# A change to a kernel

A Trainium2 kernel in raw Bass. Each change is traced through the code before it is run; then its result is given, and at the end why.

## The inputs

From the reference program:

~~~python
D_MODEL = 1024
BATCH = 1
SEQ = 512
DEPTH = 1
DEC_BATCH = 8
DEC_SEQ = 4
PAST_LEN = 4096
PAGE_SIZE = 128
RET_HEADS = 4
RET_QK_DIM = D_MODEL // 8
RET_V_DIM = D_MODEL // 4
RET_CHUNK = 128
RET_THETA = 10000.0
RET_QK = RET_HEADS * RET_QK_DIM
RET_V = RET_HEADS * RET_V_DIM
ATT_GROUPS = ((128, 1), (512, 4), (2048, 16))
N_GROUPS = 3
ATT_HEADS = 4
ATT_HEAD_DIM = 64
ROPE_DIM = ATT_HEAD_DIM // 4
ROPE_THETA = 500000.0
BAND_BLOCK = 128
ATT_W = N_GROUPS * ATT_HEADS * ATT_HEAD_DIM
ATT_OUT = ATT_HEADS * ATT_HEAD_DIM
D_FF = 2816
CONV_W = 3
EPS = 1e-6
IN_WIDTHS = (RET_QK, RET_QK, RET_V, RET_V, ATT_W, ATT_W, ATT_W, D_MODEL, D_MODEL)
D_IN = 2 * RET_QK + 2 * RET_V + 3 * ATT_W + 2 * D_MODEL
kernel_name = 'hybrid_retention_dilated_attn_convffn_step'
F32 = jnp.float32
_drawn_inputs = setup_inputs
def setup_inputs(seed: int = 0) -> dict:
    key = jax.random.key(seed)
    ks = jax.random.split(key, 24)
    nrm = jax.random.normal
    L = DEPTH
    def gain(k):
        return 1.0 + 0.02 * nrm(k, (L, D_MODEL), F32)
    def win_len(w):
        return min(w, PAST_LEN)
    return {
        'x_prompt': nrm(ks[0], (BATCH, SEQ, D_MODEL), F32),
        'x_sample': nrm(ks[1], (DEC_BATCH, DEC_SEQ, D_MODEL), F32),
        'cache_kv_g0': nrm(ks[2], (L, DEC_BATCH, win_len(ATT_GROUPS[0][0]), 2, ATT_HEADS, ATT_HEAD_DIM), F32),
        'cache_kv_g1': nrm(ks[3], (L, DEC_BATCH, win_len(ATT_GROUPS[1][0]), 2, ATT_HEADS, ATT_HEAD_DIM), F32),
        'cache_kv_g2': nrm(ks[4], (L, DEC_BATCH, win_len(ATT_GROUPS[2][0]), 2, ATT_HEADS, ATT_HEAD_DIM), F32),
        'state_ret': 0.5 * nrm(ks[5], (L, DEC_BATCH, RET_HEADS, RET_QK_DIM, RET_V_DIM), F32),
        'state_conv': nrm(ks[6], (L, DEC_BATCH, CONV_W - 1, 2 * D_FF), F32),
        'norm_mix_pre': gain(ks[7]),
        'w_in': nrm(ks[8], (L, D_MODEL, D_IN), F32) * D_MODEL ** -0.5,
        'w_branch_ret': nrm(ks[9], (L, RET_V, D_MODEL), F32) * RET_V ** -0.5,
        'w_branch_attn': nrm(ks[10], (L, ATT_OUT, D_MODEL), F32) * ATT_OUT ** -0.5,
        'w_out': nrm(ks[11], (L, D_MODEL, D_MODEL), F32) * D_MODEL ** -0.5,
        'norm_mix_post': gain(ks[12]),
        'norm_ffn_pre': gain(ks[13]),
        'w_ffn_up': nrm(ks[14], (L, D_MODEL, 2 * D_FF), F32) * D_MODEL ** -0.5,
        'conv_w': nrm(ks[15], (L, CONV_W, 2 * D_FF), F32) * CONV_W ** -0.5,
        'conv_b': 0.02 * nrm(ks[16], (L, 2 * D_FF), F32),
        'w_ffn_down': nrm(ks[17], (L, D_FF, D_MODEL), F32) * D_FF ** -0.5,
        'norm_ffn_post': gain(ks[18]),
    }
def setup_inputs(seed=0):
    import zlib
    import numpy as np
    out = dict(_drawn_inputs(seed))
    spreads = {}
    factors = {'norm_mix_post': 3.51, 'norm_ffn_pre': 2.754, 'conv_b': 3.427, 'norm_ffn_post': 5.004}
    for name, (base, spread) in spreads.items():
        noise = np.random.default_rng([zlib.crc32(name.encode()), seed]).standard_normal(out[name].shape)
        drawn = base * np.exp(spread * noise) if base else spread * noise
        out[name] = __import__('jax').numpy.asarray(drawn.astype(out[name].dtype))
    for name, factor in factors.items():
        out[name] = (out[name] * factor).astype(out[name].dtype)
    return out
~~~

## The kernel

This version passes the check below. Parts that the changes do not touch are left out, as marked.

~~~python
import itertools
import math
from contextlib import ExitStack
import numpy as np
import concourse.bass as bass
from concourse import mybir
D = 1024
KT = D // 128
SEQ = 512
NB = 8
DT = 4
TS = NB * DT
NTOK = SEQ + TS
HALF = NTOK // 2
TILES = 5
PAST = 4096
RH, DK, DV, CHUNK = 4, 128, 256, 128
# ... lines 18 to 20 left out
FT = DFF // 128
# ... lines 22 to 24 left out
S_RET, S_ATT, S_RG, S_GB, S_GA, S_BA = 0, 16, 34, 42, 58, 66
S_OUT = S_BA + 2
S_UP = S_OUT + 8
S_DN = S_UP + 2 * FT
NSLOT = S_DN + FT
BA_W = 256
BLOCKS = ([(S_RET + 4 * n, 4, 2, 512) for n in range(4)] + [(S_ATT + 4 * n, 4, 2, 512) for n in range(4)]
          + [(S_ATT + 16, 2, 4, 256)] + [(S_RG + 4 * n, 4, 2, 512) for n in range(2)]
          + [(S_OUT + 4 * n, 4, 2, 512) for n in range(2)] + [(S_DN + 11 * n, 11, 2, 512) for n in range(2)])
# ... lines 34 to 39 stand in the diff
def rows(i):
    return 128 if i < 4 else TS
def cols(i):
    return slice(128 * i, 128 * i + rows(i))
def band_blocks(qb):
    return range(max(qb - 1, 0), qb + 1)
# ... lines 46 to 54 left out
def psum_uses():
    order = []
    for i in range(TILES):
        for half in range(2):
            order.append((("x", i, half), 5 + (2 * i + half) % 3))
    turned = lambda b: [(("t", b, i), 5 + i % 3) for i in range(TILES)]
    order += turned(BLK_RQ) + turned(BLK_RK)
    for c in range(4):
        order.append((("S", c), 5))
        if c == 0:
            order.append((("Ss",), 6))
# ... lines 66 to 72 left out
    for n in range(1, 9):
        order += [(("pt", n - 1, e), 6 + e) for e in range(2)]
        if n < 8:
            order += [(("s", n, e), 4 + e) for e in range(2)]
            order.append((("o", n - 1), 4))
    order += [(("st",), 4), (("sn",), 5), (("o", 7), 4), (("sp",), 6), (("spn",), 4), (("sv",), 7), (("so",), 5)]
    order += [(("ba", n, half), 5 + (2 * n + half) % 3) for n in range(KT) for half in range(2)]
    order.append((("os",), 5))
    for p, i in enumerate(NORM_ORDER):
        for half in range(2):
            order.append((("h2", i, half), 5 + (2 * p + half) % 3))
    order += [(("cv", j), 5 + j % 3) for j in range(2 * FT // 4)]
    seen, out = {}, {}
    for key, bank in order:
# ... lines 87 to 91 left out
SPLIT_NO = {k: n for n, k in enumerate(SPLIT_KEYS)}
# ... lines 93 to 159 left out
def build_layer(nc, a, o):
    F, R = mybir.dt.float32, mybir.dt.float32r
# ... lines 162 to 166 left out
    T1h = sb("T1h", 0, [128, KT, NTOK], R)
    T1l = sb("T1l", 4352, [128, KT, NTOK], R)
    T1s = sb("T1s", 8704, [128, KT, TS])
# ... lines 170 to 184 left out
    ss_n, rt_n, rs_n = (col(90 + 15 * k, 15) for k in range(3))
# ... lines 186 to 188 left out
    X = (STAT + 144 + 7) // 8 * 8
# ... lines 190 to 262 left out
    xo = sb("xo", X, [128, TILES, D])
# ... lines 264 to 286 left out
    fo = sb("fo", 0, [128, TILES, D])
    gfin = sb("gfin", 5120, [128, D])
# ... lines 289 to 300 left out
    P = [ctx.enter_context(nc.psum_tensor(f"bank{n}", [128, 512], F)) for n in range(8)]
    def sem(name):
        return ctx.enter_context(nc.semaphore(name))
    w_raw = [sem(f"w_raw{n}") for n in range(2)]
    w_hi, w_lo, w_used, w_seen = sem("w_hi"), sem("w_lo"), sem("w_used"), sem("w_seen")
    b_full = sem("b_full")
# ... lines 307 to 315 left out
    g2_in, gfin_in, cvs_in = sem("g2_in"), sem("gfin_in"), sem("cvs_in")
    act_step, dve_step, pool_step = sem("act_step"), sem("dve_step"), sem("pool_step")
# ... lines 318 to 337 left out
    s_max, s_exp, o_row, os_hi, os_lo = (sem(n) for n in ("s_max", "s_exp", "o_row", "os_hi", "os_lo"))
    branch_done = sem("branch_done")
    mix_sum, mix_hi, mix_lo = sem("mix_sum"), sem("mix_hi"), sem("mix_lo")
    n_sq, n_rt, x2_ready, h_ready = sem("n_sq"), sem("n_rt"), sem("x2_ready"), sem("h_ready")
    u_evac = [sem(f"u_evac{n}") for n in range(2)]
    conv_done, tail_done, head_ready, conv_tap = sem("conv_done"), sem("tail_done"), sem("head_ready"), sem("conv_tap")
# ... lines 344 to 350 stand in the diff
        bank, n = USES[key]
        eng.wait_ge(bank_free[bank], n + 1)
    def filled(eng, key):
        bank, n = USES[key]
        eng.wait_ge(bank_full[bank], n + 1)
        return P[bank]
# ... lines 357 to 372 left out
    def _(sp):
        def load_x(i):
            sp.dma_start(xin[0:rows(i), i, :], a["x_prompt"][0, 128 * i:128 * i + 128, :] if i < 4 else
                         a["x_sample"].rearrange("b t d -> (b t) d")).then_inc(x_in[i], 16)
        load_x(0)
        sp.dma_start(gpre[:], a["norm_mix_pre"].broadcast_to([128, D])).then_inc(gpre_in, 16)
        sp.dma_start(ca_t[:, 0:128], a["tables"][:, 0:128]).then_inc(ident_in, 16)
        load_x(1)
        sp.dma_start(wraw[:, 0, :], w_dram[0]).then_inc(w_raw[0], 16)
# ... lines 382 to 384 left out
        sp.dma_start(wraw[:, 1, :], w_dram[1]).then_inc(w_raw[1], 16)
        sp.dma_start(ca_t[:, 128:CA_N], a["tables"][:, 128:CA_N]).then_inc(ca_in, 16)
        sp.dma_start(cr_t[:], a["tables_ret"]).then_inc(cr_in, 16)
        sp.dma_start(convp[:], a["conv_params"]).then_inc(convp_in, 16)
        def load(slot):
            for j in range(2):
                sp.wait_ge(w_lo, slot + (j - 1))
                sp.wait_ge(w_seen, slot + (j - 1))
                src = w_dram[bass.ds(slot + j, 1)].rearrange("a p n -> p (a n)")
                sp.dma_start(wraw[:, j, :], src).then_inc(w_raw[j], 16)
        def move(g, b, piece, pieces):
# ... lines 396 to 399 left out
            sp.dma_start(cut(o[f"s_kv_g{g}"], 0), cut(kv_dram[g], DT * 512)).then_inc(windows_moved, 16)
        def load_beside_moves(first, b0):
            with sp.Fori(0, NB // 2) as it:
# ... lines 403 to 412 left out
        with sp.Fori(0, (S_UP + 2 - 42) // 2) as it:
            load(it * 2 + 42)
        load_beside_moves(S_UP + 2, NB // 2)
        with sp.Fori(0, (NSLOT - S_UP - 42) // 2) as it:
            load(it * 2 + (S_UP + 42))
        sp.wait_ge(k_out, 16 * (NG + 2))
        sp.wait_ge(av_out, 16 * (NG + 1))
        for g in range(NG):
            W = GROUPS[g][0]
            for which in range(2):
                sp.dma_start(o[f"s_kv_g{g}"][0, :, W - DT:W, which].rearrange("b t h d -> b t (h d)"),
# ... lines 424 to 435 stand in the diff
        def step(ins):
            steps[0] += 1
            ins.then_inc(pool_step, 1)
            pool.wait_ge(pool_step, steps[0])
        nc.gpsimd.memset(ss_r[:], 1.0).then_inc(cleared, 1)
        nc.gpsimd.memset(eps[:], EPS).then_inc(cleared, 1)
        nc.gpsimd.memset(vs[:], 0.0).then_inc(cleared, 1)
        nc.gpsimd.memset(qm[:], 0.0).then_inc(cleared, 1)
        for j in range(2):
            pool.wait_ge(w_hi, j + 1)
            nc.gpsimd.tensor_tensor(wlo[:, j, :], wraw[:, j, :], whi[:, j, :].bitcast(F), ALU.subtract).then_inc(w_lo, 1)
# ... lines 447 to 453 left out
        def store_prompt(which, g, prompt, signal):
            order = "(p n) h d -> p n (h d)" if which and g else "(n p) h d -> p n (h d)"
            dst = o[f"p_kv_g{g}"][0, 0, :, which].rearrange(order, p=128)
            pool.dma_start(dst, prompt[:, 4 - min(GROUPS[g][0], SEQ) // 128:4]).then_inc(signal, 16)
        pool.wait_ge(w_used, 2)
# ... lines 459 to 463 left out
        for c in range(4):
            if c:
                filled(pool, ("U", c - 1, 1))
            nc.gpsimd.tensor_tensor(kd[:].rearrange("p (h d) -> p h d", h=RH),
                                    RBk[:, c, :].rearrange("p (h d) -> p h d", h=RH),
                                    crv("kdec").unsqueeze(2).broadcast_to([128, RH, 128]), ALU.mult
# ... lines 470 to 472 left out
            step(nc.gpsimd.tensor_tensor(ks[0:TS], RBk[0:TS, 4, 128 * c:128 * c + 128],
                                         crv("kdecs")[0:TS, c:c + 1].broadcast_to([TS, 128]), ALU.mult))
            nc.gpsimd.tensor_copy(ks3[0:TS], ks[0:TS])
            step(nc.gpsimd.tensor_copy(ks3[TS:2 * TS], ks[0:TS]))
            step(nc.gpsimd.tensor_tensor(ks3[2 * TS:3 * TS], ks[0:TS], ks3[0:TS].bitcast(F), ALU.subtract))
            nc.gpsimd.tensor_tensor(km[0:3 * TS], ks3[0:3 * TS].bitcast(F).unsqueeze(1).broadcast_to([3 * TS, NB, 128]),
                                    crv("kown")[0:3 * TS].unsqueeze(2).broadcast_to([3 * TS, NB, 128]), ALU.mult
# ... lines 480 to 525 left out
        step(nc.gpsimd.memset(qbd[:], 0.0))
        for g in range(NG):
            for hp in range(2):
                for par in range(2):
                    dst = qbd[64 * par:64 * par + 64, g, hp, :].rearrange("p (n h) -> p n h", h=4)[:, :, 2 * hp + par]
                    last = nc.gpsimd.tensor_copy(dst, aqT[64 * par:64 * par + 64, 2 * g + hp, SEQ:NTOK])
        last.then_inc(qbd_ready, 1)
        pool.wait_ge(av_out, 16 * (NG + 1))
        pool.wait_ge(w_used, S_GA)
# ... lines 535 to 556 left out
        for i in range(TILES):
            r = rows(i)
# ... lines 559 to 562 left out
        pool.wait_ge(w_used, S_UP)
# ... lines 564 to 566 left out
        step(nc.gpsimd.memset(ub[:, :, :, 0:2], 0.0))
# ... lines 568 to 578 left out
                    nc.gpsimd.tensor_copy(cvt[:, bass.ds(tile * 18, 2)], ub[:, q, j, SEQ:SEQ + 2])
                    nc.gpsimd.tensor_copy(cvt[:, bass.ds(tile * 18 + 2, 16)].rearrange("p (b t) -> p b t", t=2),
                                          u_s[:, :, 4:6]).then_inc(tail_done, 1)
        for j in range(2 * FT // 4):
            emptied(pool, ("cv", j))
            pool.dma_start(o["p_conv"][0, 0, :, 512 * j:512 * j + 512], cvrow[0:2, j % 2, :]).then_inc(cv_out[j % 2], 16)
# ... lines 585 to 595 stand in the diff
        for n in range(2):
            pool.wait_ge(cv_out[n], 32 * (6 - n))
    @block.scalar
    def _(act):
        steps = [0]
        def step(ins):
            steps[0] += 1
            ins.then_inc(act_step, 1)
            act.wait_ge(act_step, steps[0])
        def w_split(s):
            act.wait_ge(w_raw[s % 2], 16 * (s // 2 + 1))
            if S_OUT <= s <= S_OUT + 4:
                act.wait_ge(w_used, S_BA)
            elif s in (S_OUT + 5, S_UP):
                act.wait_ge(w_used, S_BA + (1 if s == S_UP else 2))
            elif s in (S_OUT + 6, S_OUT + 7):
                act.wait_ge(mix_sum, KT)
            elif s >= 2:
                act.wait_ge(w_used, s - 1)
            nc.scalar.activation(w_halves(s)[0], wraw[:, s % 2, :], ACT.Copy).then_inc(w_hi, 1)
        def split_evac(key, Th, Ts, k0, i):
            b = filled(act, key)
            n = rows(i)
            src = b[:, 0:4 * n].rearrange("p (k n) -> p k n", k=4)
            c = cols(i) if key[0] != "h2" else HEAD_COLS[i]
            ins = nc.scalar.activation(Th[:, k0:k0 + 4, c], src, ACT.Copy)
            if i == 4 and Ts is not None:
                ins = nc.scalar.activation(Ts[:, k0:k0 + 4, :], src, ACT.Copy)
            ins.then_inc(split_hi, 1)
        def tile_end(bi, i):
            if i == 3:
                act.wait_ge(w_used, sum(BLOCKS[bi][:2]))
            else:
                act.wait_ge(b_full, 4 * bi + (2, 3, 4, 0, 1)[i])
        def sample_rows(b, width, dst, scales):
            quarter = width // 4
            ends, at_ = [], 0
            for w, scale in scales:
                at_ += w
                ends.append((at_, scale))
            for j in range(4):
                scale = next(s for end, s in ends if quarter * (j + 1) <= end)
                ins = nc.scalar.activation(dst[:, quarter * j:quarter * j + quarter], b[32 * j:32 * j + TS, 0:quarter],
                                           ACT.Copy, scale=scale)
            return ins
        def evac_block(bi, dst, sample_dst, scales):
            tile_end(bi, 4)
            sample_rows(P[4], BLOCKS[bi][3], sample_dst, scales).then_inc(b_free[4], 1)
            for i in range(4):
                tile_end(bi, i)
                at_ = 0
                for w, scale in scales:
                    ins = nc.scalar.activation(dst(i)[:, at_:at_ + w], P[i][:, at_:at_ + w], ACT.Copy, scale=scale)
                    at_ += w
                ins.then_inc(b_free[i], 1)
        def turn_evac(bi):
            for i in range(TILES):
                b = filled(act, ("t", bi, i))
                n = rows(i)
                src = b[:, 0:4 * n].rearrange("p (k n) -> p k n", k=4)
                if bi == BLK_RQ:
                    parts = ((qT, 0, 0, 4),)
                elif bi == BLK_RK:
                    parts = ((kT, 0, 0, 4),)
                elif bi == BLK_AQ:
                    parts = ((aqT, 0, 0, 4),)
                elif bi == BLK_AQK:
                    parts = ((aqT, 4, 0, 2), (akT, 0, 2, 2))
                else:
                    parts = ((akT, 2, 0, 4),)
                for dst, d0, s0, k in parts:
                    to, of = dst[:, d0:d0 + k, cols(i)], src[:, s0:s0 + k, :]
                    if dst is aqT and i < 4:
# ... lines 669 to 672 left out
        def half_squares(first_bi, x, junk_, base):
            for i in range(TILES):
                r = rows(i)
                if base + i:
                    act.wait_ge(half_sq, base + i)
                act.wait_ge(b_free[i], first_bi + 1)
                nc.scalar.activation(junk_[0:r, 0:512], x[0:r, i, 0:512], ACT.Square, accum_out=ss_h[0:r, i:i + 1]
                                     ).then_inc(half_sq, 1)
            act.wait_ge(half_sq, base + TILES)
# ... lines 682 to 688 stand in the diff
                    src = P[i][:, :]
                else:
                    act.wait_ge(b_free[4], bi + 1)
# ... lines 692 to 703 stand in the diff
                nc.scalar.activation(junk[0:r], xin[0:r, i, :], ACT.Square, accum_out=ss_x[0:r, i:i + 1]).then_inc(x_sq, 1)
# ... lines 705 to 715 stand in the diff
            BLK_RV: (lambda i: vt[:, i, 0:512], ((512, 1.0),)),
            BLK_RV + 1: (lambda i: vt[:, i, 512:1024], ((512, 1.0),)),
            BLK_AQ: (lambda i: RBq[:, i, :], ((512, HD ** -0.5),)),
            BLK_AQK: (lambda i: RBq[:, i, :], ((256, HD ** -0.5), (256, 1.0))),
            BLK_AK: (lambda i: RBq[:, i, :], ((512, 1.0),)),
# ... lines 721 to 755 left out
        for bi in range(BLK_RG):
            first, n = BLOCKS[bi][:2]
            for s in range(n - 1):
                w_split(first + s + 2)
# ... lines 760 to 776 left out
            dst, scales = dests[bi]
            evac_block(bi, dst, sample_dst[bi], scales)
            w_split(first + n + 1)
# ... lines 780 to 784 left out
        for g in range(2):
            bi = BLK_RG + g
            first, n = BLOCKS[bi][:2]
            for s in range(n - 1):
                w_split(first + s + 2)
# ... lines 790 to 795 left out
            sample_rows(P[4], 512, tmp_s[0:TS, :], ((512, 1.0),)).then_inc(b_free[4], 1)
            for j in range(TILES):
                if j == 0:
                    act.wait_ge(b_free[4], bi + 1)
                    dst, src = etmp[0:TS, 0, :], tmp_s[0:TS, :]
                else:
                    tile_end(bi, j - 1)
                    dst, src = etmp[:, j % 2, :], P[j - 1][:, :]
                if j >= 2:
                    act.wait_ge(r_ready, 5 * g + j - 1)
                nc.scalar.activation(dst, src, ACT.Tanh, scale=0.5).then_inc(e_ready, 1)
# ... lines 807 to 830 left out
        for s in range(16):
# ... lines 832 to 842 left out
            if s % 2 == 0:
                act.wait_ge(w_used, S_GB + s + 1)
# ... lines 845 to 847 left out
                nc.scalar.activation(gexp[:, HALF:NTOK], P[1][:, 0:HALF], ACT.Tanh, scale=0.5).then_inc(a_free[0], 1)
# ... lines 849 to 851 left out
        def sample_turned():
# ... lines 853 to 857 left out
            for g in range(2):
                src = b[:, 128 * (g + 1):128 * (g + 2)].rearrange("p (q j h) -> p q j h", q=4, j=8)
                dst = pad1[:, g, :].rearrange("p (q r) -> p q r", q=4)
# ... lines 861 to 873 left out
        for n in range(KT):
# ... lines 875 to 879 left out
            act.wait_ge(w_used, S_GA + n + 1)
            p = n % 2
            nc.scalar.activation(sga[:, n, 0:HALF], P[2 * p][:, 0:HALF], ACT.Tanh, scale=0.5)
            nc.scalar.activation(sga[:, n, HALF:NTOK], P[2 * p + 1][:, 0:HALF], ACT.Tanh, scale=0.5).then_inc(a_free[p], 1)
# ... lines 884 to 895 left out
        def out_evac(i):
            tile_end(BLK_OUT, i)
            nc.scalar.activation(xo[:, i, 0:512], P[i][:, :], ACT.Copy).then_inc(b_free[i], 1)
        def half_square(i):
            r = rows(i)
            act.wait_ge(b_free[i], BLK_OUT + 1)
            nc.scalar.activation(njunk[0:r, 0:512], xo[0:r, i, 0:512], ACT.Square, accum_out=ss_h[0:r, i:i + 1]
                                 ).then_inc(half_sq, 1)
        w_split(S_OUT + 4)
        tile_end(BLK_OUT, 4)
        sample_rows(P[4], 512, xo[0:TS, 4, 0:512], ((512, 1.0),)).then_inc(b_free[4], 1)
# ... lines 907 to 913 left out
        act.wait_ge(half_sq, 1)
        half_square(0)
        w_split(S_OUT + 7)
        for i in (1, 2, 3):
            act.wait_ge(half_sq, i + 1)
            half_square(i)
        act.wait_ge(half_sq, TILES)
# ... lines 921 to 924 left out
        def mixed_root(p):
# ... lines 926 to 930 left out
            else:
                b = filled(act, ("os",))
                sample_rows(b, 512, xo[0:TS, 4, 512:1024], ((512, 1.0),)).then_inc(b_free[4], 1)
# ... lines 934 to 941 left out
        def hidden_root(p):
# ... lines 943 to 945 left out
            nc.scalar.activation(njunk[0:r], xo[0:r, i, :], ACT.Square, accum_out=ss_n[0:r, 5 + i:6 + i]).then_inc(n_sq, 1)
# ... lines 947 to 968 left out
        def columns(at, n, j):
            q, t1 = n % 2, 2 * n + j + 1
            act.wait_ge(w_used, at * 2 + (S_UP + t1))
# ... lines 972 to 976 left out
            nc.scalar.activation(ub[:, q, j, 258:2 + SEQ], P[2 * j + 1][:, 0:256], ACT.Copy).then_inc(u_evac[j], 1)
# ... lines 978 to 1008 left out
        first, n = BLOCKS[BLK_DN][:2]
        for s in range(2 * n):
            if s == n - 1:
                evac_block(BLK_DN, lambda i: fo[:, i, 0:512], fo[0:TS, 4, 0:512], ((512, 1.0),))
            if s == n:
                half_squares(BLK_DN, fo, fjunk, TILES)
            if s == 2 * n - 1:
                tile_end(BLK_DN + 1, 4)
                sample_rows(P[4], 512, fo[0:TS, 4, 512:1024], ((512, 1.0),)).then_inc(b_free[4], 1)
            if first + s + 2 < NSLOT:
                w_split(first + s + 2)
        roots(BLK_DN + 1, fo, fjunk, 10, y_sq, y_rt)
    @block.tensor
    def _(pe):
        mm = nc.tensor.matmul
        def open_bank(key):
# ... lines 1025 to 1027 left out
            return P[bank], bank_full[bank]
        def turn(key, srcs, n, m=128):
            b, full = open_bank(key)
            for k, src in enumerate(srcs):
                last = nc.tensor.transpose(b[0:m, k * n:(k + 1) * n], src, ident[0:n, 0:n])
            last.then_inc(full, 1)
        def b_block(bi, Th, Tl, Ts, between=None, ready=None, operand=None, tail=1, ahead=0):
            first, n, per, w = BLOCKS[bi]
            quarter = w // 4
            def part(i, k, slot, kk):
                st, sp_ = k == 0, k == n * per - 1
                if k == 0:
                    if ready:
                        ready(i)
                    if bi:
                        pe.wait_ge(b_free[i], bi)
                Wh, Wl = whi[:, slot % 2, kk * w:(kk + 1) * w], wlo[:, slot % 2, kk * w:(kk + 1) * w]
                xh, xl = Th(k, cols(i)), Tl(k, cols(i))
                one = mm(P[i][:, 0:w], xh, Wh, start=st, stop=False)
                mm(P[i][:, 0:w], xh, Wl, start=False, stop=False)
                return one, mm(P[i][:, 0:w], xl, Wh, start=False, stop=sp_)
            def sample_part(s):
                slot = first + s
                pe.wait_ge(w_raw[slot % 2], 16 * (slot // 2 + 1))
                if operand:
                    operand(s * per + per - 1)
# ... lines 1054 to 1059 left out
                for kk in range(per):
                    k = s * per + kk
                    for j in range(4):
                        at_ = kk * w + quarter * j
                        made.append(mm(P[4][32 * j:32 * j + TS, 0:quarter], Ts(k), wraw[:, slot % 2, at_:at_ + quarter],
                                       start=k == 0, stop=k == n * per - 1))
                return made
            K = []
            for s in range(n):
                slot = first + s
                late = s == 0 and ready
                pair = range(s, min(s + 2, n)) if s % 2 == 0 else ()
                if not late:
                    for both in pair:
# ... lines 1074 to 1088 stand in the diff
                            last.then_inc(b_full, 1)
                else:
                    for k in K:
                        for i in tiles:
                            one, last = part(i, *k)
                            ones.append(one)
                if late:
                    made = [one for both in pair for one in sample_part(both)]
                    made[0].then_inc(w_used, 1)
                    made[-1].then_inc(w_seen, len(pair))
                else:
                    if pair:
                        ones[0].then_inc(w_seen, len(pair) + (ahead if s + 2 >= n else 0))
                    last.then_inc(w_used, tail if s == n - 1 else 1)
                K = []
                if between:
                    between(s)
        def a_tile(slot, Th, Tl, kt, banks, mid=None, w0=0):
            for half in range(2):
                if half and mid:
                    mid()
                dst = P[banks + half][:, 0:HALF]
                c = slice(HALF * half, HALF * half + HALF)
                for k in range(kt):
                    cut = slice(w0 + 128 * k, w0 + 128 * k + 128)
                    Wh, Wl = whi[:, slot % 2, cut], wlo[:, slot % 2, cut]
                    mm(dst, Wh, Th[:, k, c], start=k == 0, stop=False)
                    mm(dst, Wh, Tl[:, k, c], start=False, stop=False)
                    last = mm(dst, Wl, Th[:, k, c], start=False, stop=k == kt - 1)
            return last
        pe.wait_ge(ident_in, 16)
        def turn_wide(key, src, i, par):
            for half in range(2):
                turn((key, i, half), [src[0:rows(i), par, 128 * k:128 * k + 128] for k in range(4 * half, 4 * half + 4)],
                     rows(i))
# ... lines 1124 to 1126 left out
        T1 = (lambda k, c: T1h[:, k, c], lambda k, c: T1l[:, k, c], lambda k: T1s[:, k, :])
        T1_by_class = (lambda k, c: T1h[:, k, c.start // 128:SEQ:4], lambda k, c: T1l[:, k, c.start // 128:SEQ:4], T1[2])
        def turn_block(bi):
            src = RBk if bi == BLK_RK else RBq
            for i in range(TILES):
                pe.wait_ge(rope_done, 5 * ROPE_BLOCKS.index(bi) + i + 1)
                turn(("t", bi, i), [src[0:rows(i), i, 128 * k:128 * k + 128] for k in range(4)], rows(i))
# ... lines 1134 to 1146 left out
        def outputs(c):
# ... lines 1148 to 1151 left out
            for j in range(2):
                b, full = open_bank(("O", c, j))
                for e in range(2):
                    h = 2 * j + e
                    dst = b[:, DV * e:DV * e + DV]
                    last = mm(dst, PT[:, h, :], vt[:, c, DV * h:DV * h + DV], start=True, stop=c == 0)
                    if c:
                        last = mm(dst, qd[:, h, :], state[:, h, :], start=False, stop=True)
# ... lines 1160 to 1220 left out
        def att_scores(n):
# ... lines 1222 to 1224 left out
            for g in (1, 2):
                for r in range(4):
                    for e in range(2):
                        half = slice(64 * e, 64 * e + 64)
# ... lines 1229 to 1232 left out
            for e in range(2):
                half = slice(64 * e, 64 * e + 64)
# ... lines 1235 to 1271 left out
        for s in range(16):
            slot, n = S_GB + s, s // 2
# ... lines 1274 to 1293 left out
            pe.wait_ge(w_lo, slot + 1)
            if n:
                pe.wait_ge(a_free[s % 2], n)
            if s % 2 == 0:
                a_tile(slot, T1h, T1l, KT, 0, middle).then_inc(w_used, 1)
            else:
                a_tile(slot, rTh, rTl, KT, 2, middle).then_inc(w_used, 1)
# ... lines 1301 to 1343 left out
        for n in range(KT):
# ... lines 1345 to 1348 left out
            pe.wait_ge(w_lo, S_GA + n + 1)
            pe.wait_ge(a_free[n % 2], 8 + n // 2)
            a_tile(S_GA + n, T1h, T1l, KT, 2 * (n % 2)).then_inc(w_used, 1)
# ... lines 1352 to 1361 left out
        def branch(n):
            slot, w0 = S_BA + n // 4, BA_W * (n % 4)
            pe.wait_ge(w_lo, slot + 1)
            for half in range(2):
                b, full = open_bank(("ba", n, half))
                dst = b[:, 0:HALF]
# ... lines 1368 to 1375 left out
        def branch_slot_done(n):
            emptied(pe, ("ba", n, 1))
            pe.sem_inc(w_used, 1)
        def out_sample(bi, s, b):
            first, n, per, w = BLOCKS[bi]
            slot, quarter = first + s, w // 4
            pe.wait_ge(w_raw[slot % 2], 16 * (slot // 2 + 1))
# ... lines 1383 to 1389 left out
        def out_tile(bi, i, s, seen=0, full=False):
            first, n, per, w = BLOCKS[bi]
            hi, lo = w_halves(first + s)
            for kk in range(per):
# ... lines 1394 to 1398 left out
                if full and kk == 0:
                    one.then_inc(b_full, 1)
# ... lines 1401 to 1409 left out
        def out_step(s):
            pe.wait_ge(mix_lo, 2 * s + 2)
            last = out_sample(BLK_OUT, s, P[4])
            last.then_inc(b_full if s == 3 else w_seen, 1)
            if s == 3:
                second_sample(0)
            pe.wait_ge(w_lo, S_OUT + s + 1)
            for i in range(4):
# ... lines 1418 to 1420 left out
                if s == 3:
                    if i < 3:
                        last.then_inc(b_full, 1)
                    else:
                        last.then_inc(w_used, 4)
# ... lines 1426 to 1444 left out
        def out_rows(p, turned):
            i = NORM_ORDER[p]
            pe.wait_ge(b_free[i], BLK_OUT + 1)
            for s in range(4):
                if p == 1:
                    pe.wait_ge(w_lo, S_OUT + 4 + s + 1)
# ... lines 1451 to 1455 left out
            if i == 3:
                last.then_inc(w_used, 4)
            else:
                last.then_inc(b_full, 1)
# ... lines 1460 to 1463 left out
        def up_half(j, half):
            at_, width = UP_HALVES[half]
            dst = P[2 * j + half][:, 0:width]
# ... lines 1467 to 1481 left out
        pe.wait_ge(w_lo, S_UP + 1)
# ... lines 1483 to 1486 left out
        pe.wait_ge(w_lo, S_UP + 2)
# ... lines 1488 to 1494 left out
        up_half(0, 1).then_inc(w_used, 1)
        up_half(1, 1).then_inc(w_used, 1)
        def up_pair(at, n):
            for j in range(2):
                pe.wait_ge(w_lo, at * 2 + (S_UP + 2 * n + j + 1))
                pe.wait_ge(u_evac[j], at + (n + 1))
                up_half(j, 0)
                up_half(j, 1).then_inc(w_used, 1)
# ... lines 1503 to 1519 left out
        b_block(BLK_DN, lambda k, c: fh[:, k, c], lambda k, c: fl[:, k, c], lambda k: fs[:, k, :], between=conv_tail,
                operand=lambda k: pe.wait_ge(f_lo, k + 2))
        b_block(BLK_DN + 1, lambda k, c: fh[:, k, c], lambda k, c: fl[:, k, c], lambda k: fs[:, k, :], tail=2)
    @block.vector
    def _(dve):
        v = nc.vector
        steps = [0]
        def step(ins):
            steps[0] += 1
            ins.then_inc(dve_step, 1)
            dve.wait_ge(dve_step, steps[0])
        def w_split(s):
            dve.wait_ge(w_hi, s + 1)
            hi, lo = w_halves(s)
            v.tensor_tensor(lo, wraw[:, s % 2, :], hi.bitcast(F), ALU.subtract).then_inc(w_lo, 1)
        def split_evac(key, Th, Tl, k0, i):
            b = filled(dve, key)
            n = rows(i)
            dve.wait_ge(split_hi, SPLIT_NO[key] + 1)
            src = b[:, 0:4 * n].rearrange("p (k n) -> p k n", k=4)
            c = cols(i) if key[0] != "h2" else HEAD_COLS[i]
            hi = Th[:, k0:k0 + 4, c].bitcast(F)
            v.tensor_tensor(Tl[:, k0:k0 + 4, c], src, hi, ALU.subtract).then_inc(bank_free[USES[key][0]], 1)
        def norm_scale(out, x, root, rs, gain):
            step(v.reciprocal(rs, root))
            return v.scalar_tensor_tensor(out, x, rs, gain, ALU.mult, ALU.mult)
        rope_tiles = [0]
        def rope(bi):
            buf = RBk if bi == BLK_RK else RBq
            for i in range(TILES):
                r = rows(i)
# ... lines 1551 to 1554 left out
                if bi in (BLK_RQ, BLK_RK):
# ... lines 1556 to 1559 left out
                    v.tensor_tensor(ropet[0:r, 0, :].rearrange("p (k d) -> p k d", k=8),
                                    buf[0:r, i, :].rearrange("p (k d) -> p k d", k=8), cos, ALU.mult)
                    for side in range(2):
                        last = v.tensor_tensor(tn[:, :, side, :], x[:, :, 1 - side, :],
                                               sin[:, side, :].unsqueeze(1).broadcast_to([r, RH, 64]), ALU.mult)
                    step(last)
                    v.tensor_tensor(buf[0:r, i, :], ropet[0:r, 0, :], ropet[0:r, 1, :], ALU.add).then_inc(rope_done, 1)
                else:
# ... lines 1568 to 1570 left out
                    cos = cav("acos", TILES)[0:r, i, :].unsqueeze(1).broadcast_to([r, 8, 16])
                    sin = cav("asin", TILES)[0:r, i, :]
                    v.tensor_tensor(tc, x, cos, ALU.mult)
                    for side in range(2):
                        last = v.tensor_tensor(tn[:, :, 8 * side:8 * side + 8], x[:, :, 8 - 8 * side:16 - 8 * side],
                                               sin[:, 8 * side:8 * side + 8].unsqueeze(1).broadcast_to([r, 8, 8]), ALU.mult)
# ... lines 1577 to 1592 stand in the diff
        dve.wait_ge(cleared, 4)
        def decayed(c):
            key = ("S", c)
            b = filled(dve, key)
            if c:
                filled(dve, ("O", c - 1, 1))
                v.tensor_tensor(qd[:], qT[:, :, cols(c)], crv("qdec", RH), ALU.mult).then_inc(qd_ready, 1)
            v.tensor_tensor(PT[:], b[:, :].rearrange("p (h n) -> p h n", h=RH), crv("decT", RH), ALU.mult
                            ).then_inc(bank_free[USES[key][0]], 1)
            if c == 0:
                b = filled(dve, ("Ss",))
                v.tensor_tensor(PTs[0:TS], b[0:TS, 0:128].rearrange("p (h n) -> p h n", h=RH), crv("decTs", RH)[0:TS], ALU.mult
# ... lines 1605 to 1607 left out
        def state_update(c, j):
            key = ("U", c, j)
            b = filled(dve, key)
            for e in range(2):
# ... lines 1612 to 1615 left out
                else:
                    ins = v.scalar_tensor_tensor(state[:, h, :], state[:, h, :], GAMMA_CHUNK[h], src, ALU.mult, ALU.add)
            ins.then_inc(bank_free[USES[key][0]], 1)
        def sample_queries(h):
            if h >= 2:
                filled(dve, ("Os", h - 2))
            dst = bass.AP(qm, (h % 2) * 256, [[512, 128], [36, NB], [1, DT]])
            v.tensor_tensor(dst, qT[:, h, SEQ:NTOK].rearrange("p (b t) -> p b t", t=DT),
                            crv("qdecs", RH)[:, h, :].rearrange("p (b t) -> p b t", t=DT), ALU.mult).then_inc(qm_ready, 1)
# ... lines 1625 to 1627 left out
        def new_sample_states(h):
            for p in range(4):
                key = ("Us", h, p)
                b = filled(dve, key)
                v.scalar_tensor_tensor(S0[:, p], S0[:, p], GAMMA_STEP[h], b[:, :].rearrange("p (e n) -> p e n", e=2),
                                       ALU.mult, ALU.add).then_inc(bank_free[USES[key][0]], 1)
            if h + 2 < RH:
                sample_queries(h + 2)
        for bi in range(BLK_RG):
            first, n = BLOCKS[bi][:2]
            for s in range(n - 1):
                w_split(first + s + 2)
# ... lines 1640 to 1646 left out
            w_split(first + n + 1)
# ... lines 1648 to 1651 left out
            if bi == BLK_AV2:
                dve.wait_ge(rt_ready, 1)
                step(v.reciprocal(rs_r[:], rt_r[:]))
                step(v.tensor_scalar(rs_r[:], rs_r[:], 0.5, None, ALU.mult))
        def gate_tile(g, j):
            dve.wait_ge(e_ready, 5 * g + j + 1)
            if j:
                i = j - 1
                t, out, r = etmp[:, j % 2, :], vt[:, i, :], 128
                v.scalar_tensor_tensor(t, t, 1.0, P[i][:, :], ALU.add, ALU.mult).then_inc(b_free[i], 1)
                dve.wait_ge(b_free[i], BLK_RG + g + 1)
            else:
                i = 4
                t, out, r = etmp[0:TS, 0, :], vs[0:TS, :], TS
                step(v.scalar_tensor_tensor(t, t, 1.0, tmp_s[0:TS, :], ALU.add, ALU.mult))
# ... lines 1667 to 1673 left out
        def sample_piece():
# ... lines 1675 to 1682 left out
            v.tensor_reduce(sTk[:, g, 16 * b + 4 * t:16 * b + 4 * t + 8], prod[:].rearrange("p (k d) -> p k d", d=HD), AX.X,
                            ALU.add).then_inc(s_step, 1)
# ... lines 1685 to 1698 left out
        def score_max(n):
# ... lines 1700 to 1703 left out
            for e in range(2):
# ... lines 1705 to 1710 left out
                v.tensor_scalar(nm[:, e:e + 1], mx[:, e, 0:1], -1.0, None, ALU.mult).then_inc(maxed, 1)
        def normalise(n):
            w = score_width(n // 2)
            for e in range(2):
                dve.wait_ge(exped, 2 * n + e + 1)
                step(v.reciprocal(rden[:, e:e + 1], den[:, e:e + 1]))
                v.tensor_scalar(sc[:, e, 0:w], sc[:, e, 0:w], rden[:, e:e + 1], None, ALU.mult).then_inc(probs, 1)
# ... lines 1718 to 1729 left out
        for s in range(16):
# ... lines 1731 to 1741 left out
            if s % 2:
                dve.wait_ge(w_used, S_GB + s + 1)
# ... lines 1744 to 1747 left out
        def sample_softmax():
# ... lines 1749 to 1756 left out
            v.tensor_scalar(nm[:, 0:1], rden[:, 0:1], -1.0, None, ALU.mult).then_inc(s_max, 1)
            dve.wait_ge(s_exp, 1)
            step(v.reciprocal(rden[:, 1:2], den[:, 0:1]))
            v.tensor_scalar(srow[:], srow[:], rden[:, 1:2], None, ALU.mult).then_inc(s_probs, 1)
        def sample_own_head():
            b = filled(dve, ("sv",))
            v.tensor_tensor(osel[:], b[:, 0:256].rearrange("p (h d) -> p h d", h=AH),
                            cav("hsel").unsqueeze(2).broadcast_to([128, AH, HD]), ALU.mult).then_inc(bank_free[7], 1)
            emptied(dve, ("sv",))
            v.tensor_reduce(orow[:], osel[:].rearrange("p h d -> p d h"), AX.X, ALU.add).then_inc(o_row, 1)
# ... lines 1767 to 1780 left out
        def branch_gated(n):
# ... lines 1782 to 1791 left out
            v.tensor_tensor(mtmp[:, n % 3, :], mtmp[:, n % 3, :], mixr[:, n, :], ALU.add).then_inc(mix_sum, 1)
# ... lines 1793 to 1799 left out
        def half_means(count):
            dve.wait_ge(half_sq, count)
            v.tensor_scalar(ss_h[:, 0:4], ss_h[:, 0:4], 1.0 / D, EPS, ALU.mult, ALU.add)
            v.tensor_scalar(ss_h[0:TS, 4:5], ss_h[0:TS, 4:5], 1.0 / D, EPS, ALU.mult, ALU.add).then_inc(half_bias, 1)
        def scaled(out, x, i, at_, gain, signal):
            r = rows(i)
            rs = rs_n[0:r, at_ + i:at_ + i + 1]
            step(v.reciprocal(rs, rt_n[0:r, at_ + i:at_ + i + 1]))
            src = P[i][:, :] if i < 4 else x[0:r, 4, 512:1024]
            ins = v.scalar_tensor_tensor(out[0:r, 512:1024], src, rs, gain[0:r, 512:1024], ALU.mult, ALU.mult)
            if i < 4:
                ins.then_inc(b_free[i], 1)
            v.scalar_tensor_tensor(out[0:r, 0:512], x[0:r, i, 0:512], rs, gain[0:r, 0:512], ALU.mult, ALU.mult
                                   ).then_inc(signal, 1)
# ... lines 1814 to 1818 left out
        def mixed(p):
# ... lines 1820 to 1822 left out
            scaled(tmpn[:, p % 2, :], xo, i, 0, gpost, x_scaled)
            dve.wait_ge(x_again[i], 16)
            dve.wait_ge(x_scaled, p + 1)
            v.tensor_tensor(xo[0:r, i, :], tmpn[0:r, p % 2, :], xr[0:r, i, :], ALU.add).then_inc(x2_ready, 1)
        def hidden(p):
            i = NORM_ORDER[p]
            r = rows(i)
# ... lines 1830 to 1832 left out
            norm_scale(hn[0:r, p % 2, :], xo[0:r, i, :], rt_n[0:r, 5 + i:6 + i], rs_n[0:r, 5 + i:6 + i], gffn[0:r]
                       ).then_inc(h_ready, 1)
        def hidden_lo(p):
            for half in range(2):
                split_evac(("h2", NORM_ORDER[p], half), T1h, T1l, 4 * half, NORM_ORDER[p])
# ... lines 1838 to 1849 left out
        w_split(S_UP + 1)
# ... lines 1851 to 1856 left out
        with dve.Fori(0, up_loop) as it:
            for q in range(2):
                for j in range(2):
                    t1 = 2 * q + j + 1
                    dve.wait_ge(w_hi, it * 4 + (S_UP + t1 + 2))
                    v.tensor_tensor(wlo[:, j, :], wraw[:, j, :], whi[:, j, :].bitcast(F), ALU.subtract).then_inc(w_lo, 1)
# ... lines 1863 to 1869 left out
                    v.tensor_scalar(cb[:, j, 0:CW], ub[:, q, j, 2:UW], tap(2), tap(3), ALU.mult, ALU.add).then_inc(conv_tap, 1)
                    dve.wait_ge(conv_tap, it * 8 + (2 * t1 - 1))
                    v.scalar_tensor_tensor(cb[:, j, 0:CW], ub[:, q, j, 1:UW - 1], tap(1), cb[:, j, 0:CW], ALU.mult, ALU.add
                                           ).then_inc(conv_tap, 1)
                    dve.wait_ge(conv_tap, it * 8 + 2 * t1)
                    v.scalar_tensor_tensor(cb[:, j, 0:CW], ub[:, q, j, 0:UW - 2], tap(0), cb[:, j, 0:CW], ALU.mult, ALU.add
# ... lines 1876 to 1879 left out
                v.tensor_tensor(cb[:, 0, 0:CW], cb[:, 0, 0:CW], cb[:, 1, 0:CW], ALU.mult).then_inc(f_done, 1)
# ... lines 1881 to 1892 left out
            v.tensor_copy(cvrow[0:18, j % 2, :], b[0:18, :]).then_inc(bank_free[USES[key][0]], 1)
        first, n = BLOCKS[BLK_DN][:2]
        for s in range(2 * n):
            if s == 2 * n - 1:
                half_means(2 * TILES)
            if first + s + 2 < NSLOT:
# ... lines 1899 to 1912 stand in the diff
_OUTS = (("y_prompt", (1, SEQ, D)), ("y_sample", (NB, DT, D)),
         ("p_kv_g0", (1, 1, 128, 2, AH, HD)), ("p_kv_g1", (1, 1, 512, 2, AH, HD)), ("p_kv_g2", (1, 1, 512, 2, AH, HD)),
         ("p_ret", (1, 1, RH, DK, DV)), ("p_conv", (1, 1, 2, 2 * DFF)),
         ("s_kv_g0", (1, NB, 128, 2, AH, HD)), ("s_kv_g1", (1, NB, 512, 2, AH, HD)), ("s_kv_g2", (1, NB, 2048, 2, AH, HD)),
         ("s_ret", (1, NB, RH, DK, DV)), ("s_conv", (1, NB, 2, 2 * DFF)))
def weight_stream(w_in, w_branch_ret, w_branch_attn, w_out, w_ffn_up, w_ffn_down):
    def b_slots(w, per):
        k, n = w.shape
        return w.reshape(k // (128 * per), per, 128, n).transpose(0, 2, 1, 3).reshape(-1, 128, per * n)
# ... lines 1922 to 1927 left out
    parts = [b_slots(ret[:, 512 * n:512 * n + 512], 2) for n in range(4)]
    parts += [b_slots(att[:, 512 * n:512 * n + 512], 2) for n in range(4)]
    parts.append(b_slots(att[:, 2048:], 4))
    parts += [b_slots(rg[:, 512 * n:512 * n + 512], 2) for n in range(2)]
    parts.append(np.stack([a_slots(gr), a_slots(w_branch_ret)], 1).reshape(-1, 128, SLOT))
    parts.append(a_slots(ga))
    parts.append(a_slots(w_branch_attn).reshape(2, 4, 128, BA_W).transpose(0, 2, 1, 3).reshape(2, 128, SLOT))
    parts += [b_slots(w_out[:, 512 * n:512 * n + 512], 2) for n in range(2)]
    up = a_slots(w_ffn_up)
    parts.append(np.stack([up[:FT], up[FT:]], 1).reshape(-1, 128, SLOT))
    parts += [b_slots(w_ffn_down[:, 512 * n:512 * n + 512], 2) for n in range(2)]
    return np.concatenate(parts, 0)
# ... lines 1940 to 1959 left out
~~~

## The check

Each version is built for the chip and then run in the instruction-level simulator with its race detector on. The run must end, and the outputs must be finite and agree with the reference within bounds. A version can fail by a data race, a semaphore race, a deadlock, NaN or inf, wrong values, a read of memory that it has not written, or a refusal by the build. The simulator fills memory that was never written with NaN and refuses most reads of bytes that still belong to an earlier tile.

## Change 1, to the kernel above

~~~diff
--- before.py
+++ after.py
@@ -34,6 +34,7 @@
 BLK_RQ, BLK_RK, BLK_RV, BLK_AQ, BLK_AQK, BLK_AK, BLK_AV, BLK_AV2, BLK_RG, BLK_OUT, BLK_DN = 0, 1, 2, 4, 5, 6, 7, 8, 9, 11, 13
 ROPE_BLOCKS = (BLK_RQ, BLK_RK, BLK_AQ, BLK_AQK, BLK_AK)
 NORM_ORDER = (4, 0, 1, 2, 3)
+LAST_ORDER = (4, 0, 1, 2, 3)
 ROOTS = {key: n + 1 for n, key in enumerate((("m", 0), ("m", 1), ("h", 0), ("h", 1), ("m", 2), ("h", 2), ("m", 3), ("h", 3), ("m", 4), ("h", 4)))}
 HEAD_COLS = {0: slice(0, 128), 1: slice(128, 256), 4: slice(256, 288), 2: slice(288, 416), 3: slice(416, 544)}
 UP_HALVES = ((0, 288), (288, 256))
@@ -344,7 +345,6 @@
     gelu_done, f_done, f_hi, f_lo = sem("gelu_done"), sem("f_done"), sem("f_hi"), sem("f_lo")
     half_sq, half_bias, x_scaled = sem("half_sq"), sem("half_bias"), sem("x_scaled")
     y_sq, y_rt, y_ready = sem("y_sq"), sem("y_rt"), sem("y_ready")
-    y_scaled, y_half = sem("y_scaled"), sem("y_half")
     y_out = sem("y_out")
     cv_out = [sem(f"cv_out{n}") for n in range(2)]
     def emptied(eng, key):
@@ -424,12 +424,13 @@
                              new_kv_dram[:, which, 256 * g:256 * g + 256].rearrange("(b t) n -> b t n", b=NB)
                              ).then_inc(windows_moved, 16)
         sp.wait_ge(windows_moved, 16 * (NB * (8 + 2 + 1) + 2 * NG))
-        for i in range(TILES):
-            sp.wait_ge(y_ready, i + 1)
-            sp.wait_ge(y_half, i + 1)
+        for p, i in enumerate(LAST_ORDER):
             dst = o["y_prompt"][0, 128 * i:128 * i + 128, :] if i < 4 else o["y_sample"].rearrange("b t d -> (b t) d")
-            sp.dma_start(dst, fo[0:rows(i), i, :]).then_inc(y_out, 16)
-        sp.wait_ge(y_out, 16 * TILES)
+            parts = ((0, 512), (512, 1024)) if p == TILES - 1 else ((0, 1024),)
+            for c0, c1 in parts:
+                sp.wait_ge(y_ready, 2 * p + c1 // 512)
+                sp.dma_start(dst[:, c0:c1], fo[0:rows(i), i, c0:c1]).then_inc(y_out, 16)
+        sp.wait_ge(y_out, 16 * (TILES + 1))
     @block.gpsimd
     def _(pool):
         steps = [0]
@@ -585,11 +586,6 @@
             pool.dma_start(o["s_conv"][0].rearrange("b t n -> (b t) n")[:, 512 * j:512 * j + 512], cvrow[2:18, j % 2, :]
                            ).then_inc(cv_out[j % 2], 16)
         pool.dma_start(gfin[:], a["norm_ffn_post"].broadcast_to([128, D])).then_inc(gfin_in, 16)
-        for i in range(TILES):
-            pool.wait_ge(y_scaled, i + 1)
-            r = rows(i)
-            nc.gpsimd.tensor_tensor(fo[0:r, i, 0:512], fo[0:r, i, 0:512], xo[0:r, i, 0:512], ALU.add
-                                    ).then_inc(y_half, 1)
         pool.wait_ge(state_out_done, 16)
         pool.wait_ge(k_out, 16 * (NG + 2))
         pool.wait_ge(av_out, 16 * (NG + 1))
@@ -682,7 +678,7 @@
             step(nc.scalar.activation(junk_[:, 0:1], eps[:, 0:1], ACT.Sqrt))
         def roots(bi, x, junk_, at_, squared, rooted):
             act.wait_ge(half_bias, 2)
-            for i in range(TILES):
+            for p, i in enumerate(LAST_ORDER):
                 r = rows(i)
                 if i < 4:
                     tile_end(bi, i)
@@ -692,12 +688,12 @@
                     src = x[0:r, 4, 512:1024]
                 nc.scalar.activation(junk_[0:r, 0:512], src, ACT.Square, accum_out=ss_n[0:r, at_ + i:at_ + i + 1]
                                      ).then_inc(squared, 1)
-                act.wait_ge(squared, i + 1)
+                act.wait_ge(squared, p + 1)
                 nc.scalar.activation(rt_n[0:r, at_ + i:at_ + i + 1], ss_n[0:r, at_ + i:at_ + i + 1], ACT.Sqrt, scale=1.0 / D,
                                      bias=ss_h[0:r, i:i + 1]).then_inc(rooted, 1)
         act.wait_ge(cleared, 2)
         step(nc.scalar.activation(rt_x[:, 0:1], eps[:, 0:1], ACT.Sqrt))
-        for i in range(TILES + 2):
+        for i in range(TILES + 1):
             if i < TILES:
                 r = rows(i)
                 act.wait_ge(x_in[i], 16)
@@ -705,11 +701,13 @@
                 act.wait_ge(x_sq, i + 1)
                 nc.scalar.activation(rt_x[0:r, i:i + 1], ss_x[0:r, i:i + 1], ACT.Sqrt, scale=1.0 / D,
                                      bias=eps[0:r, 0:1]).then_inc(x_rt, 1)
-            if i >= 2:
+            if i == 1:
+                w_split(0)
+            if i:
                 for half in range(2):
-                    split_evac(("x", i - 2, half), T1h, T1s, 4 * half, i - 2)
-            if i in (1, 2):
-                w_split(i - 1)
+                    split_evac(("x", i - 1, half), T1h, T1s, 4 * half, i - 1)
+            if i == 2:
+                w_split(1)
         dests = {
             BLK_RQ: (lambda i: RBq[:, i, :], ((512, 1.0),)),
             BLK_RK: (lambda i: RBk[:, i, :], ((512, DK ** -0.5),)),
@@ -1074,15 +1072,22 @@
                         made = sample_part(both)
                     if s % 2 == 0 and s + 2 >= n:
                         made[-1].then_inc(b_full, 1)
-                pe.wait_ge(w_lo, slot + 1)
+                last_two = tail == 2 and s == n - 1
+                if not last_two:
+                    pe.wait_ge(w_lo, slot + 1)
                 K += [(s * per + kk, slot, kk) for kk in range(per)]
                 if tail == 2 and s == n - 2:
                     continue
                 tiles = range(4)
                 ones = []
+                if last_two:
+                    for i in range(2):
+                        for k in K[:per]:
+                            ones.append(part(i, *k)[0])
+                    pe.wait_ge(w_lo, slot + 1)
                 if s == n - 1 or late:
                     for i in tiles:
-                        for k in K:
+                        for k in K[per:] if last_two and i < 2 else K:
                             one, last = part(i, *k)
                             ones.append(one)
                         if s == n - 1 and i != 3:
@@ -1577,16 +1582,16 @@
                     step(last)
                     v.tensor_tensor(x, tc, tn, ALU.add).then_inc(rope_done, 1)
         dve.wait_ge(gpre_in, 16)
-        for i in range(TILES + 2):
+        for i in range(TILES + 1):
             if i < TILES:
                 r = rows(i)
                 dve.wait_ge(x_rt, i + 1)
                 if i >= 2:
                     filled(dve, ("x", i - 2, 1))
                 norm_scale(xn[0:r, i % 2, :], xin[0:r, i, :], rt_x[0:r, i:i + 1], rs_x[0:r, i:i + 1], gpre[0:r]).then_inc(x_norm, 1)
-            if i >= 2:
+            if i:
                 for half in range(2):
-                    split_evac(("x", i - 2, half), T1h, T1l, 4 * half, i - 2)
+                    split_evac(("x", i - 1, half), T1h, T1l, 4 * half, i - 1)
         dve.wait_ge(w_lo, 2)
         dve.wait_ge(ca_in, 16)
         dve.wait_ge(cr_in, 16)
@@ -1899,14 +1904,29 @@
                 w_split(first + s + 2)
             if s < 11:
                 conv_rows(s)
-        dve.wait_ge(gfin_in, 16)
-        for i in range(TILES):
+            if 0 <= s - (2 * n - 1 - TILES) < TILES:
+                i = s - (2 * n - 1 - TILES)
+                dve.wait_ge(half_sq, 2 * TILES)
+                dve.wait_ge(gfin_in, 16)
+                step(v.tensor_tensor(fo[0:rows(i), i, 0:512], fo[0:rows(i), i, 0:512], gfin[0:rows(i), 0:512], ALU.mult))
+        for p, i in enumerate(LAST_ORDER):
             r = rows(i)
-            dve.wait_ge(y_rt, i + 1)
-            scaled(fo[:, i, :], fo, i, 10, gfin, y_scaled)
-            dve.wait_ge(y_scaled, i + 1)
-            v.tensor_tensor(fo[0:r, i, 512:1024], fo[0:r, i, 512:1024], xo[0:r, i, 512:1024], ALU.add
-                            ).then_inc(y_ready, 1)
+            rs = rs_n[0:r, 10 + i:11 + i]
+            if i < 4:
+                if i == 3:
+                    dve.wait_ge(w_used, NSLOT)
+                else:
+                    dve.wait_ge(b_full, 4 * (BLK_DN + 1) + 2 + i)
+                src = P[i][:, :]
+            else:
+                dve.wait_ge(y_sq, 1)
+                src = fo[0:r, 4, 512:1024]
+            step(v.tensor_tensor(fo[0:r, i, 512:1024], src, gfin[0:r, 512:1024], ALU.mult))
+            dve.wait_ge(y_rt, p + 1)
+            step(v.reciprocal(rs, rt_n[0:r, 10 + i:11 + i]))
+            for half in range(2):
+                c = slice(512 * half, 512 * half + 512)
+                v.scalar_tensor_tensor(fo[0:r, i, c], fo[0:r, i, c], rs, xo[0:r, i, c], ALU.mult, ALU.add).then_inc(y_ready, 1)
     ctx.close()
 _INS = ("x_prompt", "x_sample", "cache_kv_g0", "cache_kv_g1", "cache_kv_g2", "state_ret", "norm_mix_pre",
         "norm_mix_post", "norm_ffn_pre", "norm_ffn_post")
~~~

### Trace

1. The hunks in the diff's order.
 - `LAST_ORDER = (4, 0, 1, 2, 3)` is a new constant.
 - Semaphores `y_scaled` and `y_half` are removed.
 - The SP tail stores `fo` in `LAST_ORDER`, the last tile in two halves, on `y_ready` and `y_out`.
 - The Pool tail loses its five adds on `fo[.., 0:512]`.
 - ACT `roots` walks `LAST_ORDER` and waits for `squared` at `p + 1`.
 - The ACT x loop drains one trip sooner and moves `w_split(0)` and `w_split(1)`.
 - PE `b_block`, for `tail == 2`, runs part of K on tiles 0 and 1 before the last `w_lo` wait.
 - The DVE x loop drains one trip sooner.
 - The DVE tail multiplies `fo[.., 0:512]` by `gfin` during block 14. Its final loop then reads `P[i]` directly.

2. Can the x phase deadlock? `psum_uses` gives x(0,0) bank 5, x(0,1) bank 6, x(1,0) bank 7, x(1,1) bank 5, x(2,0) bank 6.
 - ACT trip 0 does square and root 0. Trip 1 does square and root 1, `w_split(0)`, then `split_evac(("x", 0, ..))`. Trip 2 does square 2, evacuates x1, then `w_split(1)`. Trip 5 evacuates x4.
 - DVE trip 0 norms tile 0. Trip 1 norms tile 1 and evacuates x0. Trip 2 waits `filled(dve, ("x", 0, 1))`, norms tile 2 into `xn` slot 0, and evacuates x1.
 - x0's transposes need norm 0 and no later norm, and x(1,1) needs bank 5 freed by x(0,0)'s DVE evacuation in trip 1. That evacuation waits `split_hi` 1, which ACT raises in its trip 1 after `w_split(0)`.
 - `w_split(0)` waits only on a weight load that SP issues without a dependency.
 - The PE lines calling `turn_wide` for x are left out, so their waits are unseen. The visible chain moves only forward.

3. Are all five tiles drained? `range(TILES + 1)` is 0..5 and `i - 1` is 0..4, so all ten halves are drained in `SPLIT_NO` order on both engines. `xn` slot 0 is overwritten only after x(0,1) is filled, which follows x0's last transpose. `w_hi` still rises for slot 0, then slot 1, and Pool's two waits match. The phase closes.

4. `b_block(BLK_DN + 1)`: n = 11, per = 2.
 - At s = 9, K gains k = 18 and 19, then `continue`. At s = 10 the pair is (10,), and `made[-1]` raises `b_full` to 57. K is k = 18..21.
 - `last_two` runs k = 18, 19 on tiles 0 and 1. It then waits `w_lo` for slot `NSLOT - 1`.
 - Tiles 0 and 1 take `K[2:]`, k = 20, 21. Tiles 2 and 3 take all four. Every k reaches every bank once, and stop falls on k = 21.
 - `late` is false, because `ready` is not given. The `wait_ge(b_free..)` sits at k = 0 and is untouched.

5. Can the early pieces read unsplit weights? k = 18 and 19 use the slot whose `w_lo` was waited for at s = 9, where `last_two` is false. The last slot uses the other parity. Its ACT split needs `w_used >= s - 1 = NSLOT - 2`, reached when relative slot 8 is done. Slot 9's halves stay intact, since no later slot overwrites them.

6. Counts: `ones[0]` carries `w_seen`, and it is issued after `made`. The Trainium skill's TensorE page says matmuls complete in program order, so this signal covers the sample reads. `b_full` becomes 58, 59, 60 for tiles 0, 1, 2, and `w_used` gets +2 to reach `NSLOT`. ACT's `tile_end` and DVE's waits `4 * 14 + 2 + i` and `NSLOT` agree with these values.

7. Early gain multiply: s - 16 in 0..4 gives s = 16..20, tiles 0..4.
 - It waits `half_sq >= 10`. ACT reaches 10 inside `half_squares` at s = 11, before `w_split(first + 13)`. DVE has already seen later `w_hi`, so nothing cycles.
 - The squares have finished reading the ungained first halves, so the statistics stay right.
 - `gfin_in` comes from Pool after cv 10 is emptied, which DVE does at s = 10. Pool does not need later DVE work.
 - `step` orders the in-place result. `half_means` at s = 21 still runs before `roots` needs `half_bias` 2.

8. Final DVE loop, tile 4: `y_sq >= 1` means ACT's Square of `fo[0:TS, 4, 512:1024]` has completed, so the in-place overwrite is safe. The operation is stepped, then `y_rt >= 1`, then a stepped reciprocal. The two halves compute `fo * rs + xo`. The formula equals the old gain, scale and residual. All inputs start at partition 0, and each instruction has at most one PSUM operand.

9. Tile 0: does anything order DVE's `src = P[i][:, :]` with ACT's Square of `P[0]`?
 - ACT waits `b_full >= 58` in `tile_end`, and DVE waits the same 58.
 - DVE's previous wait, `y_rt >= 1`, covers tile 4 only. The next, `y_rt >= 2`, comes after its read.
 - So two reads of one bank and quadrant have no order. Tile 3 has the same shape through `w_used`.
 - Both only read, and the destinations differ (`fjunk`, `fo`), so no byte is raced over and values do not depend on order. The PSUM page, however, names ACT reads beside DVE reads as a hardware collision. Whether the simulator's detector reports two reads is not shown in the printed lines. This place stays open.

10. Are `P[i]` or `fo` written afterwards? PE is on other banks while tile 0 is read, and nothing writes `P[0]` again. `fo[.., 512:1024]` of tiles 0..3 has no other writer in the tail. Where `fh` and `fl` lie is left out. `fo` first halves across the same range are already written by `evac_block` while PE reads them.

11. SP: tile p < 4 waits `2p + 2`: 2, 4, 6, 8. Tile 3 waits 9 and 10. DVE raises 1..10 in queue order. `y_out` gets six increments, 96 = `16 * (TILES + 1)`. No wait on `y_scaled` or `y_half` remains in the printed lines, and Pool's removed adds are now in DVE's fused operation.

12. ACT `roots` in the new order: `squared` and `rooted` are both p + 1. `ss_n` and `rt_n` stay indexed by i, and DVE reads `10 + i` after `y_rt >= p + 1`. Indices agree.

13. Weighing: counts, order, values and slots close. The riskiest new access is DVE's read of `P[i]` beside ACT's Square. Its data is closed by `dve.wait_ge(b_full, 4 * (BLK_DN + 1) + 2 + i)` and `dve.wait_ge(w_used, NSLOT)`, but bank sharing between the two readers is not closed. The forecast is a pass, with a bank conflict on this pair as the main alternative.

Verdict before the run: it passes the check (chance of passing: 62 in 100).

### Result

The version failed with a data race.

~~~text
PsumBankConflict: PSUM bank conflict (core 0): DVE READ(bank0) and the earlier Activation READ(bank0) both use PSUM bank 0, partitions 0-31, and nothing orders them: the earlier instruction is Activation instruction #754 and engine DVE is only synchronized with Activation instructions through #753.
Prior Instruction I-2344 : ACT Activation wait:S[b_full]>=58 out=[dt.float32@fjunk_144_set:[[1024, 128], [1, 512]], dt.float32@stat_57_set+100:[[144, 128], [1, 1]]] in=[dt.float32@bank0_set:[[512, 128], [1, 512]], 0, 1, 0] func=ActivationFunctionType.Square  update:S[y_sq]++1
Current Instruction I-9500 : DVE TensorTensor wait:S[b_full]>=58 out=[dt.float32@fo_142_set+512:[[5120, 128], [1, 512]]] in=[dt.float32@bank0_set:[[512, 128], [1, 512]], dt.float32@gfin_143_set+512:[[1024, 128], [1, 512]]] op=AluOpType.mult  update:S[dve_step]++1
~~~

## Trying a fix

Step 9 found it and left it open. DVE's TensorTensor and ACT's Square (#754) both read bank0 after only `b_full`>=58. `y_sq` must reach `p + 1` before DVE reads each `P[i]`, which also mends tiles 1, 2 and 3.

~~~diff
--- before.py
+++ after.py
@@ -1913,13 +1913,6 @@
             r = rows(i)
             rs = rs_n[0:r, 10 + i:11 + i]
-            if i < 4:
-                if i == 3:
-                    dve.wait_ge(w_used, NSLOT)
-                else:
-                    dve.wait_ge(b_full, 4 * (BLK_DN + 1) + 2 + i)
-                src = P[i][:, :]
-            else:
-                dve.wait_ge(y_sq, 1)
-                src = fo[0:r, 4, 512:1024]
+            dve.wait_ge(y_sq, p + 1)
+            src = P[i][:, :] if i < 4 else fo[0:r, 4, 512:1024]
             step(v.tensor_tensor(fo[0:r, i, 512:1024], src, gfin[0:r, 512:1024], ALU.mult))
             dve.wait_ge(y_rt, p + 1)
~~~

ACT raises `y_sq` once per tile in `LAST_ORDER`, so `p + 1` means its Square of this `P[i]` has finished. That Square followed `tile_end`, so PE's last write is covered too. ACT's later squares use other banks, and ACT never waits on this DVE loop, so no cycle arises. The gain multiply still precedes `y_rt`. The remaining risk is a fault hidden in the last stores or an unseen overlap of `fo`. Chance of passing: 90 in 100.

The patched version passed the check.

The pass confirms that the `y_sq` wait removes the conflict and that no second fault hid behind it in the simulator; the patched version was not run on a chip. It cures the fault with no more order than the bank needs. It gives up the overlap of DVE's gain multiply with ACT's Square on the same tile, while the multiply still stands ahead of the `y_rt` wait.

## Why change 1 failed

The rule that decides the case is the Trainium skill's PSUM page: two engines may not access one bank and quadrant together, reads against reads included. It measured ScalarE-read with VectorE-read raising `PSUM_COLLISION` and mostly returning wrong data. A chip would be harmed when the reads overlap, which a shared release makes likely (not run). Before the change, `dve.wait_ge(y_rt, i + 1)` stood ahead of `scaled`, which reads `P[i]`, so the Square had finished.

The trace in hindsight. Step 9 found the exact pair and even cited the collision page, but went wrong with "Both only read, and the destinations differ (`fjunk`, `fo`), so no byte is raced over and values do not depend on order." A bank conflict does not need a shared written byte, and colliding reads can return wrong data, so values can depend on timing. The step left the detector's view of two reads open, and the result shows that it reports them.

Step 13 then forecast a pass with its riskiest access unclosed. Tile 4 in the same loop did have `dve.wait_ge(y_sq, 1)`, as step 8 saw; the bank tiles had no equivalent until the patched version. Step 9 named tiles 0 and 3 only, but tiles 1 and 2 share the gap. The counts in steps 4 to 6 recount correctly.

To carry over. When a change moves one engine's access to a PSUM bank ahead of the wait that ordered it after another engine's access to the same bank and quadrant, check that some wait still orders the two, even if both only read. A wait by both engines on the same TensorE increment orders neither against the other.
